# A change to a kernel

A Trainium2 kernel in raw Bass for eight cores. Each change is traced through the code before it is run; then its result is given, and at the end why.

## The inputs

From the reference program:

~~~python
D_MODEL = 2048
BATCH = 1
SEQ = 8192
DEPTH = 1
MIX_WIDTH = D_MODEL
ATTN_WIDTH = MIX_WIDTH // 2
GMLP_WIDTH = MIX_WIDTH - ATTN_WIDTH
N_DIFF_HEADS = 8
DIFF_HEAD_DIM = ATTN_WIDTH // (2 * N_DIFF_HEADS)
DIFF_V_DIM = 2 * DIFF_HEAD_DIM
N_GMLP_GROUPS = 8
GMLP_GROUP_DIM = GMLP_WIDTH // N_GMLP_GROUPS
CHUNK = 128
Q_BLOCK = 128
ROPE_THETA = 10000.0
D_FF = -(-8 * D_MODEL // (3 * 256)) * 256
RMS_EPS = 1e-6
LN_EPS = 1e-5
SUBLN_EPS = 1e-5
Q_WIDTH = 2 * N_DIFF_HEADS * DIFF_HEAD_DIM
K_WIDTH = Q_WIDTH
V_WIDTH = N_DIFF_HEADS * DIFF_V_DIM
IN_PROJ_WIDTH = Q_WIDTH + K_WIDTH + V_WIDTH + 2 * GMLP_WIDTH
def setup_inputs(seed: int = 0) -> dict:
    key = jax.random.key(seed)
    ks = jax.random.split(key, 20)
    f32 = jnp.float32
    nrm = lambda k, shape, s: jax.random.normal(k, shape, f32) * s
    gain = lambda k, shape: 1.0 + 0.01 * jax.random.normal(k, shape, f32)
    x = jax.random.normal(ks[0], (BATCH, SEQ, D_MODEL), f32)
    offset = jax.random.randint(ks[1], (BATCH, 1), 0, 1024, dtype=jnp.int32)
    positions = jnp.arange(SEQ, dtype=jnp.int32)[None, :] + offset
    return {
        "x": x,
        "positions": positions,
        "pre_mix_g": gain(ks[2], (DEPTH, D_MODEL)),
        "w_in": nrm(ks[3], (DEPTH, D_MODEL, IN_PROJ_WIDTH), D_MODEL ** -0.5),
        "lambda_q1": nrm(ks[4], (DEPTH, DIFF_HEAD_DIM), 0.1),
        "lambda_k1": nrm(ks[5], (DEPTH, DIFF_HEAD_DIM), 0.1),
        "lambda_q2": nrm(ks[6], (DEPTH, DIFF_HEAD_DIM), 0.1),
        "lambda_k2": nrm(ks[7], (DEPTH, DIFF_HEAD_DIM), 0.1),
        "subln_g": gain(ks[8], (DEPTH, DIFF_V_DIM)),
        "gmlp_ln_g": gain(ks[9], (DEPTH, GMLP_WIDTH)),
        "gmlp_ln_b": nrm(ks[10], (DEPTH, GMLP_WIDTH), 0.01),
        "w_s": nrm(ks[11], (DEPTH, N_GMLP_GROUPS, CHUNK, CHUNK), CHUNK ** -0.5),
        "b_s": nrm(ks[12], (DEPTH, N_GMLP_GROUPS, CHUNK), 0.01),
        "w_out": nrm(ks[13], (DEPTH, MIX_WIDTH, D_MODEL), MIX_WIDTH ** -0.5),
        "post_mix_g": gain(ks[14], (DEPTH, D_MODEL)),
        "pre_ffn_g": gain(ks[15], (DEPTH, D_MODEL)),
        "w_gate": nrm(ks[16], (DEPTH, D_MODEL, D_FF), D_MODEL ** -0.5),
        "w_up": nrm(ks[17], (DEPTH, D_MODEL, D_FF), D_MODEL ** -0.5),
        "w_down": nrm(ks[18], (DEPTH, D_FF, D_MODEL), D_FF ** -0.5),
        "post_ffn_g": gain(ks[19], (DEPTH, D_MODEL)),
    }
~~~

## The kernel

This version passes the check below. Parts that the changes do not touch are left out, as marked.

~~~python
import math
import numpy as np
import ml_dtypes
from contextlib import ExitStack
import concourse.bass as bass
import concourse.mybir as mybir
from concourse.bass_utils import run_bass_kernel_spmd
F32 = mybir.dt.float32
BF16 = mybir.dt.bfloat16
I32 = mybir.dt.int32
AF = mybir.ActivationFunctionType
ALU = mybir.AluOpType
AX = mybir.AxisListType
NCORES = 8
S = 8192
D = 2048
TOK = S // NCORES
NT = TOK // 128
NTA = S // 128
KC = D // 128
CW = 512
NCH = S // CW
DFF = 5632
NG = DFF // 512
INW = 5120
LAMBDA_INIT = 0.8 - 0.6 * math.exp(-0.3 * 0)
RMS_EPS = 1e-6
# ... lines 28 to 36 left out
class Chain:
    def __init__(self, eng, sem):
        self.eng = eng
        self.sem = sem
        self.n = 0
    def __call__(self, ins):
        ins.then_inc(self.sem, 1)
        self.n += 1
        self.eng.wait_ge(self.sem, self.n)
def build_nc():
    nc = bass.Bass("TRN2", target_bir_lowering=False)
    dt = nc.dram_tensor
    def din(name, shape, dtype=F32):
        return dt(name, shape, dtype, kind="ExternalInput").ap()
    xT_d = din("xT", [NCH, 128, KC, CW])
    xall_d = din("x_all", [S, D])
    pos_d = din("pos", [1, S], I32)
# ... lines 54 to 60 stand in the diff
    subg_d = din("subg", [128, 1])
    lng_d = din("lng", [1, 1024])
    lnb_d = din("lnb", [1, 1024])
    wsT_d = din("wsT", [128, 1024])
    bs_d = din("bs", [1, 1024])
    wq_d = din("w_q", [4, 128, KC, 256])
# ... lines 67 to 76 stand in the diff
    x1_scr = dt("x1_scr", [TOK, D], F32).ap()
    r_scr = dt("r_scr", [NCH, CW], F32).ap()
    es = ExitStack()
    sem = lambda name: es.enter_context(nc.semaphore(name))
    at = lambda name, kb, shape, dtype: nc.alloc_sbuf_tensor_at(name, shape, dtype, offset=SB0 + int(kb * KB))[:]
    identb = at("identb", 0, [128, 128], BF16)
    onesb = at("onesb", 0.25, [128, 128], BF16)
    sm = at("sm", 0.5, [128, 512], F32)
# ... lines 85 to 105 left out
    catT = at("catT", 148, [128, KC, TOK], BF16)
# ... lines 107 to 119 left out
    o2 = at("o2", 82, [128, 512], F32)
    rc = at("rc", 84, [128, 512], F32)
    rsn = at("rsn", 86, [128, 512], F32)
# ... lines 123 to 140 stand in the diff
    ws_in = sem("ws_in")
    ones_set = sem("ones_set")
    lam_sums = sem("lam_sums")
# ... lines 144 to 183 left out
    gate_done = sem("gate_done")
# ... lines 185 to 187 left out
    exp_done = sem("exp_done")
    av_mm = sem("av_mm")
# ... lines 190 to 192 left out
    bc_mm = sem("bc_mm")
    bc_read = sem("bc_read")
    sq_ready = sem("sq_ready")
# ... lines 196 to 211 stand in the diff
    d_hb = sem("d_hb")
    d_tr = sem("d_tr")
# ... lines 214 to 220 stand in the diff
    silu_done = sem("silu_done")
    prod_done = sem("prod_done")
    dn_mm = sem("dn_mm")
    dn_acc = sem("dn_acc")
# ... lines 225 to 232 stand in the diff
    def psbf(b):
        return ps[:, b, :].bitcast(BF16)
    def smc(i, n=1):
        return sm[:, i:i + n]
    def row_bcast(d):
# ... lines 238 to 244 stand in the diff
    gsc = smc(295)
    halfpi = smc(296)
    ssq = sm[:, 300:364]
# ... lines 248 to 260 stand in the diff
            e.dma_start(out=posi[:], in_=row_bcast(pos_d[:, c * CW:(c + 1) * CW])).then_inc(pos_in, 16)
        def broadcast_r(c):
            e.wait_ge(r_ready, c + 1)
# ... lines 264 to 267 left out
                e.wait_ge(tab_scaled, c - 1)
            e.dma_start(out=rb[c % 2], in_=row_bcast(r_scr[c:c + 1, :])).then_inc(rb_in, 16)
        e.dma_start(out=g1c, in_=g1c_d).then_inc(consts_in, 16)
# ... lines 271 to 277 stand in the diff
        for c in range(NCH):
            if c + 1 < NCH:
                e.wait_ge(pos_read, c + 1)
# ... lines 281 to 291 left out
        for g in range(4):
            e.wait_ge(k_rot, 64 + 2 * g + 2)
            for j in range(4):
                for half in range(2):
                    row = (j % 2) * 64 + half * 32
                    e.dma_start(out=qT[row:row + 32, 2 * g + j // 2, :],
                                in_=qst[g % 2][32 * j:32 * j + 32, half, :]).then_inc(q_out[g % 2], 16)
        e.dma_start(out=lnG[:], in_=row_bcast(lng_d)).then_inc(gmlp_in, 16)
        e.dma_start(out=lnB[:], in_=row_bcast(lnb_d)).then_inc(gmlp_in, 16)
        e.dma_start(out=bsb[:], in_=row_bcast(bs_d)).then_inc(gmlp_in, 16)
        for b in range(2):
            e.wait_ge(k_out[b], 16 * 32)
# ... lines 304 to 309 stand in the diff
            if h == 0:
                e.wait_ge(pj_mm, 32)
            for m in range(2):
                for half in range(2):
# ... lines 314 to 342 stand in the diff
        e.memset(onesb[:], 1.0).then_inc(ones_set, 1)
        e.memset(halfpi, 0.5 * PI).then_inc(ones_set, 1)
        e.memset(sel, 0.0).then_inc(ones_set, 1)
# ... lines 346 to 350 left out
        for hf in range(2):
            e.dma_start(out=wv[:, hf, :, :], in_=wv_d[hf]).then_inc(wv_in[hf], 16)
# ... lines 353 to 371 left out
        e.dma_start(out=wsT[:], in_=wsT_d).then_inc(ws_in, 16)
        for ci in range(2, 4):
            e.wait_ge(pj_mm, 8 * (ci - 1))
# ... lines 375 to 420 stand in the diff
            if n >= 2:
                e.wait_ge(k_read, n - 1)
            for ab in range(2):
                for k in range(KC):
                    if ab == 0 and k % 4 == 0 and first_waits:
                        e.wait_ge(x0_in[k // 4], 16)
                    ins = e.matmul(ps[:, b0 + ab, :], w[:, k, ab * 128:(ab + 1) * 128], xin(k),
                                   start=k == 0, stop=k == KC - 1)
            ins.then_inc(k_mm, 1)
        e.wait_ge(ones_set, 2)
        for c in range(NCH):
            X = xT[c % 2]
# ... lines 433 to 438 left out
            for tt in range(4):
                for hf in range(2):
                    v = 8 * c + 2 * tt + hf
                    if c == 0 and tt == 0:
                        e.wait_ge(wv_scaled, hf + 1)
                    if v >= 3:
                        e.wait_ge(v_ev, v - 2)
                    for k in range(KC):
                        ins = e.matmul(ps[:, 4 + v % 3, :], X[:, k, tt * 128:(tt + 1) * 128], wv[:, hf, k, :],
# ... lines 448 to 454 left out
        def gate_matmul(t):
# ... lines 456 to 459 left out
            for g in range(8):
                ins = e.matmul(ps[:, 4 + g // 4, (g % 4) * 128:(g % 4 + 1) * 128], vl[:, g * 128:(g + 1) * 128],
# ... lines 462 to 466 left out
        for ci in range(4):
            wb = xT[ci % 2]
            e.wait_ge(win_in[ci % 2], 16 * (ci // 2 + 1))
            for i in range(8):
# ... lines 471 to 473 left out
                if ci < 2:
                    fc, tc = i // 2, i % 2
                    for k in range(KC):
                        ins = e.matmul(ps[:, u % 4, :], wb[:, k, fc * 128:(fc + 1) * 128],
                                       hTo[:, k, tc * 512:(tc + 1) * 512], start=k == 0, stop=k == KC - 1)
                else:
                    for k in range(KC):
                        ins = e.matmul(ps[:, u % 4, :], hTo[:, k, i * 128:(i + 1) * 128], wb[:, k, :],
# ... lines 482 to 518 left out
        for n in range(64 * NB):
            bi, kt = n // 64, n % 64
            h, qc = HEAD_BLOCKS[bi]
            V = Vb[h % 2]
            e.wait_ge(exp_done, n + 1)
# ... lines 524 to 527 left out
            E = Eb[n % NE]
            first, final = kt == 0, kt == 63
            for m in range(2):
                if kt == 0 and bi >= 1:
                    e.wait_ge(o_read, 2 * (bi - 1) + m + 1)
                ins = e.matmul(ps[:, 4 + m, :], V[:, kt, :], E[:, m * 512:(m + 1) * 512], start=first, stop=final)
                if kt == 63:
                    ins.then_inc(o_mm, 1)
            if kt % 2 == 1:
                if kt == 1 and bi >= 1:
                    e.wait_ge(s_read, bi)
                for q in range(4):
                    En = Eb[(n - 1 + q // 2) % NE]
                    ins = e.matmul(ps[32 * q:32 * q + 32, 6, :], onesb[:, 0:32], En[:, (q % 2) * 512:(q % 2 + 1) * 512],
                                   start=kt == 1, stop=final, tile_position=(0, 32 * q))
                ins.then_inc(av_mm, 2)
# ... lines 544 to 548 left out
                if kt == 28:
                    square_sum(bi - 1)
# ... lines 551 to 615 stand in the diff
        def sines(c):
            ct, st = sines_of(c)
            e.wait_ge(ang_ready, c + 1)
            e.activation(st, ang, AF.Sin, scale=SC)
            e.activation(ct, kk, AF.Sin, scale=-SC, bias=halfpi).then_inc(tab_ready, 1)
        def load_xtok(T):
            if T >= 2:
                e.wait_ge(x_ssq, T - 1)
            e.dma_start(out=xtok[T % 2], in_=xall_d[T * 128:(T + 1) * 128, :]).then_inc(xtok_in[T % 2], 16)
        def square(T):
            e.wait_ge(xtok_in[T % 2], 16 * (T // 2 + 1))
            e.activation(xtok[T % 2], xtok[T % 2], AF.Square, accum_out=ssq[:, T:T + 1]).then_inc(x_ssq, 1)
            if T + 2 < NTA:
                load_xtok(T + 2)
        def root(c):
            e.wait_ge(r_var, c + 1)
            e.activation(var[:, 4 * c:4 * c + 4], var[:, 4 * c:4 * c + 4], AF.Sqrt).then_inc(r_std, 1)
        def v_evict(c, tt):
            for hf in range(2):
# ... lines 635 to 640 left out
                e.activation(vst[c % 2][:, 4 * hf:4 * hf + 4, tt, :],
                             ps[:, 4 + v % 3, :].rearrange("p (h d) -> p h d", d=128), AF.Copy,
                             scale=r[:, 4 * c + tt:4 * c + tt + 1]).then_inc(v_ev, 1)
# ... lines 644 to 650 left out
        for T in range(4):
            square(T)
        root(0)
        for hf in range(2):
            e.wait_ge(wv_in[hf], 16)
            for k in range(KC):
                ins = e.activation(wv[:, hf, k, :], wv[:, hf, k, :], AF.Copy, scale=g1c[:, k:k + 1])
# ... lines 658 to 673 left out
        for ci in range(4):
            for i in range(8):
                u = ci * 8 + i
                e.wait_ge(pj_mm, u + 1)
                if ci < 2:
                    j, tc = ci * 4 + i // 2, i % 2
                    e.activation(catT[:, j, tc * 512:(tc + 1) * 512], ps[:, u % 4, :], AF.Gelu).then_inc(gelu_done, 1)
                else:
                    c = ci - 2
                    e.activation(gvf[:, i, c * 512:(c + 1) * 512], ps[:, u % 4, :], AF.Gelu,
                                 accum_out=smc(440 + i * 2 + c)).then_inc(gelu_done, 1)
                    if ci == 3:
                        e.wait_ge(gelu_done, u + 1)
                        e.activation(gsq, gvf[:, i, :], AF.Square, accum_out=smc(470 + i)).then_inc(ln_ssq, 1)
                        e.wait_ge(ln_var, i + 1)
                        e.activation(smc(490 + i), smc(490 + i), AF.Sqrt).then_inc(ln_std, 1)
        def rsn_power(bi):
            e.wait_ge(bc_read, 3 * bi + 3)
            chain(e.activation(rsn, rsn, AF.Ln))
            e.activation(rsn, rsn, AF.Exp, scale=-0.5).then_inc(rsn_ready, 1)
        e.wait_ge(gate_done, NT)
        for n in range(64 * NB):
            b0 = 2 * (n % 2)
            e.wait_ge(sc_mm, n + 1)
            if n >= NE:
                e.wait_ge(av_mm, (n - NE) // 2 * 2 + 2)
            e.activation(Eb[n % NE], ps[:, b0:b0 + 2, :].rearrange("p a b -> p (a b)"), AF.Exp,
                         scale=0.125).then_inc(exp_done, 1)
# ... lines 702 to 736 stand in the diff
        def angles(c):
            e.wait_ge(pos_in, 16 * (c + 1))
# ... lines 739 to 742 left out
            chain(e.tensor_scalar(ang, ang, invf, None, ALU.mult))
# ... lines 744 to 750 left out
            e.scalar_tensor_tensor(kk, ang, -1.0, ang, ALU.mult, ALU.max).then_inc(ang_ready, 1)
        def scale_wk(g):
            e.wait_ge(wk_in[g], 16)
            for k in range(KC):
                ins = e.tensor_scalar(wkq[:, g, k, :], wkq[:, g, k, :], g1c[:, k:k + 1], None, ALU.mult)
            ins.then_inc(wk_scaled, 1)
        def r_variance(c):
            e.wait_ge(x_ssq, 4 * c + 4)
            e.tensor_scalar(var[:, 4 * c:4 * c + 4], ssq[:, 4 * c:4 * c + 4], 1.0 / D, RMS_EPS,
                            ALU.mult, ALU.add).then_inc(r_var, 1)
        def r_inverse(c):
            e.wait_ge(r_std, c + 1)
            e.reciprocal(r[:, 4 * c:4 * c + 4], var[:, 4 * c:4 * c + 4]).then_inc(r_ready, 1)
        def scale_tables(c):
# ... lines 765 to 768 left out
            e.tensor_tensor(sinr[c % 2], st, rb[c % 2], ALU.mult).then_inc(tab_scaled, 1)
            e.wait_ge(tab_scaled, c + 1)
        def own_hidden(c):
            for k in range(KC):
                ins = e.scalar_tensor_tensor(hTo[:, k, c * CW:(c + 1) * CW], xT[c % 2][:, k, :], g1c[:, k:k + 1],
                                             rb[c], ALU.mult, ALU.mult)
            ins.then_inc(own_h, 1)
        def rope(n, tables, out_a, out_b):
            ct, st = tables
            pa, pb = ps[:, 2 * (n % 2), :], ps[:, 2 * (n % 2) + 1, :]
# ... lines 779 to 783 left out
            e.tensor_tensor(rt[2], pb, ct, ALU.mult)
            e.tensor_tensor(rt[3], pa, st, ALU.mult).then_inc(k_read, 1)
            e.wait_ge(k_read, n + 1)
            e.tensor_tensor(out_a, rt[0], rt[1], ALU.subtract)
            e.tensor_tensor(out_b, rt[2], rt[3], ALU.add).then_inc(k_rot, 1)
        def k_rope(c, g):
            n = 4 * c + g
# ... lines 791 to 797 stand in the diff
        chain(e.tensor_tensor(lt, lamb[:, 128:192], lamb[:, 192:256], ALU.mult))
        e.reduce_sum(smc(291), lt, AX.X).then_inc(lam_sums, 1)
# ... lines 800 to 802 left out
        chain(e.tensor_tensor(neglam, smc(293), smc(292), ALU.subtract))
        chain(e.tensor_scalar(neglam, neglam, -LAMBDA_INIT, None, ALU.add))
# ... lines 805 to 842 left out
        for t in range(NT):
# ... lines 844 to 846 left out
            mean, gss, gvar, rs = smc(460 + t), smc(470 + t), smc(480 + t), smc(490 + t)
# ... lines 848 to 859 left out
            e.tensor_tensor(vlnb[t % 2], gv, lnB, ALU.add).then_inc(vln_ready, 1)
        gate_product(NT - 2)
        gate_product(NT - 1)
        for bi, (h, qc) in enumerate(HEAD_BLOCKS):
            qs = slice(qc * 512, (qc + 1) * 512)
            e.wait_ge(o_mm, 2 * bi + 1)
            e.tensor_copy(o1, ps[:, 4, :]).then_inc(o_read, 1)
            e.wait_ge(o_mm, 2 * bi + 2)
            e.tensor_copy(o2, ps[:, 5, :]).then_inc(o_read, 1)
            e.wait_ge(av_mm, 64 * (bi + 1))
# ... lines 870 to 872 left out
            e.tensor_tensor(slo, ps[:, 6, :], shi, ALU.subtract).then_inc(s_read, 1)
            e.wait_ge(o_read, 2 * bi + 2)
            for m, o in ((0, o1), (1, o2)):
                e.wait_ge(bc_mm, 3 * bi + m + 1)
                e.reciprocal(rc, ps[:, 7, :]).then_inc(bc_read, 1)
                e.wait_ge(bc_read, 3 * bi + m + 1)
                chain(e.tensor_tensor(o, o, rc, ALU.mult))
            chain(e.scalar_tensor_tensor(o1, o2, neglam, o1, ALU.mult, ALU.add))
            e.tensor_tensor(sqb, o1, o1, ALU.mult).then_inc(sq_ready, 1)
            e.wait_ge(bc_mm, 3 * bi + 3)
            e.tensor_scalar(rsn, ps[:, 7, :], 1.0 / 128, SUBLN_EPS, ALU.mult, ALU.add).then_inc(bc_read, 1)
# ... lines 884 to 939 stand in the diff
                 subln_g, gmlp_ln_g, gmlp_ln_b, w_s, b_s, w_out, post_mix_g,
                 pre_ffn_g, w_gate, w_up, w_down, post_ffn_g):
    f = lambda a: np.ascontiguousarray(np.asarray(a, dtype=np.float32))
    x = f(x)[0]
    pos = np.asarray(positions, dtype=np.int32)[0]
    invf = (10000.0 ** (-(np.arange(0, 64, 2, dtype=np.float32) / np.float32(64)))).astype(np.float32)
    ident = np.eye(128, dtype=np.float32).astype(ml_dtypes.bfloat16)
    w_in = f(w_in)[0]
    def halves_in_groups(w):
        w = w.reshape(KC, 128, 4, 4, 2, 32).transpose(2, 1, 0, 4, 3, 5)
        return np.ascontiguousarray(w.reshape(4, 128, KC, 256))
# ... lines 951 to 961 stand in the diff
        "subg": f(subln_g)[0][:, None],
        "lng": f(gmlp_ln_g)[0][None, :],
        "lnb": f(gmlp_ln_b)[0][None, :],
        "wsT": np.ascontiguousarray(f(w_s)[0].transpose(2, 0, 1).reshape(128, 1024)),
        "bs": f(b_s)[0].reshape(1, 1024),
        "w_q": halves_in_groups(w_in[:, 0:1024]),
# ... lines 968 to 977 stand in the diff
        m = dict(common)
        xr = np.roll(x, -c * TOK, axis=0)
        m["x_all"] = xr
        m["xT"] = np.ascontiguousarray(xr.reshape(NCH, CW, KC, 128).transpose(0, 3, 2, 1))
        m["pos"] = np.roll(pos, -c * TOK)[None, :]
# ... lines 983 to 990 left out
~~~

## The check

Each version is built for the chip and then run in the instruction-level simulator with its race detector on. The run must end, and the outputs must be finite and agree with the reference within bounds. A version can fail by a data race, a semaphore race, a deadlock, NaN or inf, wrong values, a read of memory that it has not written, or a refusal by the build. The simulator fills memory that was never written with NaN and refuses most reads of bytes that still belong to an earlier tile.

## Change 1, to the kernel above

~~~diff
--- before.py
+++ after.py
@@ -54,7 +54,7 @@
     invf_d = din("invf", [128, 1])
     ident_d = din("ident", [128, 128], BF16)
     g1c_d = din("g1c", [128, KC])
-    g3c_d = din("g3c", [128, KC])
+    g3_d = din("g3", [1, D])
     g2_d = din("g2", [1, D])
     g4_d = din("g4", [1, D])
     lam_d = din("lamv", [1, 256])
@@ -67,10 +67,9 @@
     wk_d = din("w_k", [4, 128, KC, 256])
     wv_d = din("w_v", [2, 128, KC, 512])
     wgm_d = din("w_gmlp", [4, 128, KC, 512])
-    wout_d = din("w_out", [D, D])
-    wg_d = din("w_gate", [D, DFF])
-    wu_d = din("w_up", [D, DFF])
-    wd_d = din("w_down", [DFF, D])
+    wout_d = din("w_out", [4, 128, KC, 512])
+    wgu_d = din("w_gate_up", [4 * NG, 128, KC, 256])
+    wd_d = din("w_down", [2 * NG, 128, 2, D])
     out_d = dt("out", [TOK, D], F32, kind="ExternalOutput").ap()
     k_all = dt("k_all", [8, 128, S], BF16).ap()
     v_all = dt("v_all", [8, 128, S], BF16).ap()
@@ -123,18 +122,25 @@
     sqb = at("sqb", 88, [128, 512], BF16)
     shi = at("shi", 89, [128, 512], BF16)
     slo = at("slo", 90, [128, 512], BF16)
-    big = at("big", 4, [128, NT, D], F32)
-    wbuf = [at("wba", 100, [128, KC, 512], BF16), at("wbb", 116, [128, KC, 512], BF16)]
-    gslot = at("gslot", 180, [128, D], F32)
-    xbD = [at("xbDa", 188, [128, D], F32), at("xbDb", 196, [128, D], F32)]
-    hb = at("hb", 68, [128, D], BF16)
-    junk = at("junk", 72, [128, D], BF16)
-    h2T = at("h2T", 100, [128, KC, TOK], BF16)
-    gub = [at("gub%d" % i, 76 + 8 * i, [128, KC, 256], BF16) for i in range(3)]
-    actT = [at("acta", 132, [128, 4, TOK], BF16), at("actb", 140, [128, 4, TOK], BF16)]
-    wdb = [at("wda", 148, [128, 4, D], BF16), at("wdb", 164, [128, 4, D], BF16)]
-    sgt = [at("sgta", 188, [128, 512], F32), at("sgtb", 190, [128, 512], F32)]
-    xb = at("xb", 196, [128, D], F32)
+    wob = [at("wo%d" % i, kb, [128, KC, 512], BF16) for i, kb in enumerate((100, 116, 4, 36))]
+    h2T = [at("h2Ta", 20, [128, 8, TOK], BF16), at("h2Tb", 52, [128, 8, TOK], BF16)]
+    mx = [at("mxa", 68, [128, D], F32), at("mxb", 76, [128, D], F32)]
+    g2b = at("g2b", 92, [128, D], F32)
+    hb = [at("hba", 132, [128, D], BF16), at("hbb", 136, [128, D], BF16)]
+    junk = at("junk", 140, [128, D], BF16)
+    xres = at("xres", 180, [128, D], F32)
+    g3b = at("g3b", 196, [128, D], F32)
+    NGU = 5
+    gu_at = (84, 188, 148, 156, 132)
+    gub = [at("gub%d" % i, gu_at[i], [128, KC, 256], BF16) for i in range(NGU)]
+    x1b = [at("x1b%d" % i, gu_at[i], [128, D], F32) for i in range(NGU)]
+    actT = [at("acta", 164, [128, 4, TOK], BF16), at("actb", 172, [128, 4, TOK], BF16)]
+    wdb = [[at("wda0", 68, [128, 2, D], BF16), at("wda1", 76, [128, 2, D], BF16)],
+           [at("wdb0", 180, [128, 2, D], BF16), at("wdb1", 196, [128, 2, D], BF16)]]
+    sgt = [at("sgta", 146, [128, 512], F32), at("sgtb", 204, [128, 512], F32)]
+    g4b = at("g4b", 92, [128, D], F32)
+    gsq_f = at("gsq_f", 140, [128, D], BF16)
+    acc = [at("acc%d" % i, kb, [128, D], F32) for i, kb in enumerate((4, 12, 36, 44, 100, 108, 116, 124))]
     ps = es.enter_context(nc.psum_tensor("ps", [128, 8, 512], F32))
     consts_in = sem("consts_in")
     gmlp_in = sem("gmlp_in")
@@ -196,16 +202,16 @@
     rsn_ready = sem("rsn_ready")
     head_done = sem("head_done")
     g2_in = sem("g2_in")
-    wo_in = [sem("wo_in0"), sem("wo_in1")]
-    xr_in = [sem("xr_in0"), sem("xr_in1")]
+    g3_in = sem("g3_in")
+    wo_in = [sem("wo_in%d" % i) for i in range(4)]
+    xr_in = sem("xr_in")
     d_mm = sem("d_mm")
     d_ev = sem("d_ev")
-    m_ssq = sem("m_ssq")
+    d_sq = sem("d_sq")
     m_var = sem("m_var")
     m_std = sem("m_std")
-    m_scaled = sem("m_scaled")
     x1_ready = sem("x1_ready")
-    x1_out = sem("x1_out")
+    x1_out = [sem("x1_out0"), sem("x1_out1")]
     n_ssq = sem("n_ssq")
     n_var = sem("n_var")
     n_std = sem("n_std")
@@ -214,7 +220,7 @@
     d_evA = sem("d_evA")
     d_evV = sem("d_evV")
     g4_in = sem("g4_in")
-    gu_in = [sem("gu_in0"), sem("gu_in1"), sem("gu_in2")]
+    gu_in = [sem("gu_in%d" % i) for i in range(NGU)]
     wd_in = [sem("wd_in0"), sem("wd_in1")]
     g_mm = sem("g_mm")
     u_mm = sem("u_mm")
@@ -225,8 +231,7 @@
     f_ssq = sem("f_ssq")
     f_var = sem("f_var")
     f_std = sem("f_std")
-    f_scaled = sem("f_scaled")
-    x1_in = sem("x1_in")
+    x1_in = [sem("x1_in%d" % i) for i in range(NGU)]
     y_ready = sem("y_ready")
     y_out = sem("y_out")
     block = es.enter_context(nc.Block())
@@ -238,7 +243,6 @@
         return d.partition_broadcast(128).rearrange("p o f -> p (o f)")
     lt = sm[:, 0:64]
     g1c = sm[:, 256:272]
-    g3c = sm[:, 272:288]
     subg = smc(288)
     invf = smc(289)
     neglam = smc(294)
@@ -248,13 +252,13 @@
     var = sm[:, 364:428]
     def sines_of(c):
         return (coso[c], sino[c]) if c < 2 else (cosr[c % 2], sinr[c % 2])
-    wout_v = wout_d.rearrange("(k p) f -> p k f", p=128)
-    wg_v = wg_d.rearrange("(k p) f -> p k f", p=128)
-    wu_v = wu_d.rearrange("(k p) f -> p k f", p=128)
-    wd_v = wd_d.rearrange("(c p) n -> p c n", p=128)
     HEAD_BLOCKS = [(h, qc) for h in range(8) for qc in range(2)]
     NB = len(HEAD_BLOCKS)
-    pieces = [(g, c, w) for g in range(NG) for c in range(2) for w in range(2)]
+    UNITS = [(0, c, f, tc) for tc in range(2) for c in range(2) for f in range(2)]
+    UNITS += [(g, c, f, tc) for g in range(1, NG) for c in range(2) for f in range(2) for tc in range(2)]
+    def last_use(p):
+        g, c = p // 4, p // 2 % 2
+        return 8 * g + (4 * c + 4 if g else 2 * c + 6)
     @block.sync
     def _(e):
         def load_pos(c):
@@ -271,7 +275,6 @@
         e.dma_start(out=invf, in_=invf_d).then_inc(consts_in, 16)
         load_pos(0)
         e.dma_start(out=identb[:], in_=ident_d).then_inc(consts_in, 16)
-        e.dma_start(out=g3c, in_=g3c_d).then_inc(consts_in, 16)
         e.dma_start(out=subg, in_=subg_d).then_inc(consts_in, 16)
         e.dma_start(out=lamb[:], in_=row_bcast(lam_d)).then_inc(consts_in, 16)
         broadcast_r(0)
@@ -304,6 +307,10 @@
             e.wait_ge(v_out[b], 16 * 8)
         e.wait_ge(k_mm, 72)
         for h in range(8):
+            if h == 2:
+                e.wait_ge(gate_done, NT)
+                e.dma_start(out=g2b, in_=row_bcast(g2_d)).then_inc(g2_in, 16)
+                e.dma_start(out=g3b, in_=row_bcast(g3_d)).then_inc(g3_in, 16)
             if h >= 2:
                 e.wait_ge(av_mm, 128 * (h - 1))
             e.dma_start(out=Vb[h % 2][:].rearrange("p k d -> p (k d)"), in_=v_all[h, :, :]).then_inc(vh_in[h % 2], 16)
@@ -314,29 +321,26 @@
                     src = k_all[2 * (h // 2) + half, (2 * (h % 2) + m) * 32:(2 * (h % 2) + m + 1) * 32, :]
                     row = m * 64 + half * 32
                     e.dma_start(out=KTb[h % 2][row:row + 32, :], in_=src).then_inc(kt_in[h % 2], 16)
-        e.wait_ge(gate_done, NT)
-        e.dma_start(out=gslot[:], in_=row_bcast(g2_d)).then_inc(g2_in, 16)
-        e.wait_ge(d_mm, 1)
         for t in range(NT):
-            if t >= 2:
-                e.wait_ge(x1_ready, t - 1)
-            e.dma_start(out=xbD[t % 2][:], in_=xall_d[t * 128:(t + 1) * 128, :]).then_inc(xr_in[t % 2], 16)
             if t >= 1:
                 e.wait_ge(x1_ready, t)
-                e.dma_start(out=x1_scr[(t - 1) * 128:t * 128, :], in_=big[:, t - 1, :]).then_inc(x1_out, 16)
+                e.dma_start(out=x1_scr[(t - 1) * 128:t * 128, :], in_=mx[(t - 1) % 2]).then_inc(x1_out[(t - 1) % 2], 16)
+            e.dma_start(out=xres, in_=xall_d[t * 128:(t + 1) * 128, :]).then_inc(xr_in, 16)
         e.wait_ge(x1_ready, NT)
-        e.dma_start(out=x1_scr[(NT - 1) * 128:NT * 128, :], in_=big[:, NT - 1, :]).then_inc(x1_out, 16)
-        e.wait_ge(m_scaled, NT)
-        e.dma_start(out=gslot[:], in_=row_bcast(g4_d)).then_inc(g4_in, 16)
-        e.wait_ge(x1_out, 16 * NT)
-        e.wait_ge(prod_done, 8 * NG)
+        e.dma_start(out=x1_scr[(NT - 1) * 128:NT * 128, :], in_=mx[(NT - 1) % 2]).then_inc(x1_out[(NT - 1) % 2], 16)
+        e.dma_start(out=g4b, in_=row_bcast(g4_d)).then_inc(g4_in, 16)
         for t in range(NT):
-            if t >= 1:
-                e.wait_ge(y_ready, t)
-                e.dma_start(out=out_d[(t - 1) * 128:t * 128, :], in_=big[:, t - 1, :]).then_inc(y_out, 16)
-            e.dma_start(out=xb[:], in_=x1_scr[t * 128:(t + 1) * 128, :]).then_inc(x1_in, 16)
-        e.wait_ge(y_ready, NT)
-        e.dma_start(out=out_d[(NT - 1) * 128:NT * 128, :], in_=big[:, NT - 1, :]).then_inc(y_out, 16)
+            if t == 0:
+                e.wait_ge(u_mm, 8 * NG)
+                for b in range(2):
+                    e.wait_ge(x1_out[b], 64)
+            if t >= NGU:
+                e.wait_ge(y_ready, t - NGU + 1)
+                e.dma_start(out=out_d[(t - NGU) * 128:(t - NGU + 1) * 128, :], in_=acc[t - NGU]).then_inc(y_out, 16)
+            e.dma_start(out=x1b[t % NGU], in_=x1_scr[t * 128:(t + 1) * 128, :]).then_inc(x1_in[t % NGU], 16)
+        for t in range(NT - NGU, NT):
+            e.wait_ge(y_ready, t + 1)
+            e.dma_start(out=out_d[t * 128:(t + 1) * 128, :], in_=acc[t]).then_inc(y_out, 16)
         e.wait_ge(y_out, 16 * NT)
     @block.gpsimd
     def _(e):
@@ -375,46 +379,44 @@
             e.dma_start(out=xT[ci % 2][:], in_=wgm_d[ci]).then_inc(win_in[ci % 2], 16)
         e.wait_ge(pj_mm, 32)
         for n in range(4):
-            if n >= 2:
-                e.wait_ge(d_mm, 8 * (n - 1))
-            e.dma_start(out=wbuf[n % 2][:], in_=wout_v[:, :, n * 512:(n + 1) * 512]).then_inc(wo_in[n % 2], 16)
-        for t in range(NT):
-            e.wait_ge(m_scaled, t + 1)
-            e.wait_ge(xr_in[t % 2], 16 * (t // 2 + 1))
-            e.tensor_tensor(big[:, t, :], big[:, t, :], xbD[t % 2][:], ALU.add).then_inc(x1_ready, 1)
-        def load_piece(i):
-            g, c, w = pieces[i]
-            src = (wg_v if w == 0 else wu_v)[:, :, g * 512 + c * 256:g * 512 + (c + 1) * 256]
-            e.dma_start(out=gub[i % 3][:], in_=src).then_inc(gu_in[i % 3], 16)
-        e.wait_ge(d_mm, 32)
+            if n == 2:
+                e.wait_ge(av_mm, 128 * 7)
+            e.dma_start(out=wob[n], in_=wout_d[n]).then_inc(wo_in[n], 16)
+        def load_piece(p):
+            e.dma_start(out=gub[p % NGU], in_=wgu_d[p]).then_inc(gu_in[p % NGU], 16)
+        def load_down(g):
+            for hf in range(2):
+                e.dma_start(out=wdb[g % 2][hf], in_=wd_d[2 * g + hf]).then_inc(wd_in[g % 2], 16)
+        e.wait_ge(gate_done, NT)
+        e.wait_ge(head_done, NB)
         load_piece(0)
         load_piece(1)
+        e.wait_ge(d_mm, 32)
         load_piece(2)
-        e.dma_start(out=wdb[0][:], in_=wd_v[:, 0:4, :]).then_inc(wd_in[0], 16)
-        for blk in range(2 * NG):
-            i = 2 * blk + 3
-            if i < len(pieces):
-                e.wait_ge(g_mm, 4 * (blk + 1))
-                load_piece(i)
-            if i + 1 < len(pieces):
-                e.wait_ge(u_mm, 4 * (blk + 1))
-                load_piece(i + 1)
-            if blk % 2 == 1 and blk // 2 + 1 < NG:
-                g = blk // 2 + 1
-                if g >= 2:
-                    e.wait_ge(dn_mm, 32 * (g - 1))
-                e.dma_start(out=wdb[g % 2][:], in_=wd_v[:, g * 4:(g + 1) * 4, :]).then_inc(wd_in[g % 2], 16)
-        for t in range(NT):
-            e.wait_ge(f_scaled, t + 1)
-            e.wait_ge(x1_in, 16 * (t + 1))
-            e.tensor_tensor(big[:, t, :], big[:, t, :], xb[:], ALU.add).then_inc(y_ready, 1)
+        load_piece(3)
+        e.wait_ge(d_tr, 2 * NT)
+        load_piece(4)
+        e.wait_ge(d_hb, NT)
+        for b in range(2):
+            e.wait_ge(x1_out[b], 64)
+        load_down(0)
+        e.wait_ge(x1_ready, NT)
+        load_down(1)
+        for p in range(NGU, 4 * NG):
+            e.wait_ge(u_mm if (p - NGU) % 2 else g_mm, last_use(p - NGU))
+            load_piece(p)
+            if p % 4 == 3 and 3 <= p // 4 <= NG - 1:
+                e.wait_ge(dn_mm, 32 * (p // 4 - 2))
+                load_down(p // 4 - 1)
+        e.wait_ge(dn_mm, 32 * (NG - 2))
+        load_down(NG - 1)
     @block.tensor
     def _(e):
-        def transpose_half(half, bank):
+        def transpose_half(rows, half, bank):
             pb = psbf(bank)
             for j in range(8):
                 k = half * 8 + j
-                ins = e.transpose(pb[:, j * 128:(j + 1) * 128], hb[:, k * 128:(k + 1) * 128], identb[:])
+                ins = e.transpose(pb[:, j * 128:(j + 1) * 128], rows[:, k * 128:(k + 1) * 128], identb[:])
             return ins
         def pair(n, w, xin, first_waits):
             b0 = 2 * (n % 2)
@@ -551,65 +553,82 @@
         sum_broadcast(NB - 1, 0)
         sum_broadcast(NB - 1, 1)
         square_sum(NB - 1)
-        e.wait_ge(exp_done, 64 * NB)
-        e.wait_ge(head_done, NB)
-        for n in range(4):
-            e.wait_ge(wo_in[n % 2], 16 * (n // 2 + 1))
-            for t in range(NT):
-                u = n * 8 + t
-                if u >= 4:
-                    e.wait_ge(d_ev, u - 3)
+        def out_tile(t):
+            for n in range(4):
+                u = 4 * t + n
+                if t == 0:
+                    e.wait_ge(wo_in[n], 16)
+                if u >= 6:
+                    e.wait_ge(d_ev, u - 5)
+                    e.wait_ge(d_sq, u - 5)
                 for k in range(KC):
-                    ins = e.matmul(ps[:, t % 4, :], catT[:, k, t * 128:(t + 1) * 128], wbuf[n % 2][:, k, :],
+                    ins = e.matmul(ps[:, u % 6, :], catT[:, k, t * 128:(t + 1) * 128], wob[n][:, k, :],
                                    start=k == 0, stop=k == KC - 1)
                 ins.then_inc(d_mm, 1)
-        for t in range(NT):
+        def transpose_tile(t):
             e.wait_ge(d_hb, t + 1)
             if t >= 1:
                 e.wait_ge(d_evA, t)
-            transpose_half(0, 6).then_inc(d_tr, 1)
-            if t >= 1:
                 e.wait_ge(d_evV, t)
-            transpose_half(1, 7).then_inc(d_tr, 1)
-        e.wait_ge(d_ev, 32)
-        for g in range(NG):
-            for c in range(2):
-                blk = g * 2 + c
-                for fcl in range(2):
-                    for tc in range(2):
-                        v = blk * 4 + fcl * 2 + tc
-                        if v < 2:
-                            e.wait_ge(d_evA, 4 * (tc + 1))
-                            e.wait_ge(d_evV, 4 * (tc + 1))
-                        else:
-                            e.wait_ge(silu_done, v - 1)
-                        if v % 4 == 0:
-                            e.wait_ge(gu_in[(2 * blk) % 3], 16 * (2 * blk // 3 + 1))
-                        wgb = gub[(2 * blk) % 3]
-                        for k in range(KC):
-                            ins = e.matmul(ps[:, tc, :], wgb[:, k, fcl * 128:(fcl + 1) * 128],
-                                           h2T[:, k, tc * 512:(tc + 1) * 512], start=k == 0, stop=k == KC - 1)
-                        ins.then_inc(g_mm, 1)
-                        if v >= 2:
-                            e.wait_ge(prod_done, v - 1)
-                        if v % 4 == 0:
-                            e.wait_ge(gu_in[(2 * blk + 1) % 3], 16 * ((2 * blk + 1) // 3 + 1))
-                        wub = gub[(2 * blk + 1) % 3]
-                        for k in range(KC):
-                            ins = e.matmul(ps[:, 2 + tc, :], wub[:, k, fcl * 128:(fcl + 1) * 128],
-                                           h2T[:, k, tc * 512:(tc + 1) * 512], start=k == 0, stop=k == KC - 1)
-                        ins.then_inc(u_mm, 1)
-            e.wait_ge(prod_done, 8 * (g + 1))
-            e.wait_ge(wd_in[g % 2], 16 * (g // 2 + 1))
-            for t in range(NT):
-                for n in range(4):
-                    w = g * 32 + t * 4 + n
-                    if w >= 4:
-                        e.wait_ge(dn_acc, w - 3)
+            transpose_half(hb[t % 2], 0, 6).then_inc(d_tr, 1)
+            transpose_half(hb[t % 2], 1, 7).then_inc(d_tr, 1)
+        def gate_up(v):
+            g, c, f, tc = UNITS[v]
+            p = 4 * g + 2 * c
+            if v >= 2:
+                e.wait_ge(silu_done, v - 1)
+            e.wait_ge(gu_in[p % NGU], 16 * (p // NGU + 1))
+            for k in range(KC):
+                ins = e.matmul(ps[:, v % 2, :], gub[p % NGU][:, k, f * 128:(f + 1) * 128],
+                               h2T[k // 8][:, k % 8, tc * 512:(tc + 1) * 512], start=k == 0, stop=k == KC - 1)
+            ins.then_inc(g_mm, 1)
+            p += 1
+            if v >= 2:
+                e.wait_ge(prod_done, v - 1)
+            e.wait_ge(gu_in[p % NGU], 16 * (p // NGU + 1))
+            for k in range(KC):
+                ins = e.matmul(ps[:, 2 + v % 2, :], gub[p % NGU][:, k, f * 128:(f + 1) * 128],
+                               h2T[k // 8][:, k % 8, tc * 512:(tc + 1) * 512], start=k == 0, stop=k == KC - 1)
+            ins.then_inc(u_mm, 1)
+        def down(first, groups):
+            for g in groups:
+                e.wait_ge(prod_done, 8 * (g + 1))
+                e.wait_ge(wd_in[g % 2], 32 * (g // 2 + 1))
+            for i in range(32):
+                t, n = i // 4, i % 4
+                w = first + i
+                if w >= 4:
+                    e.wait_ge(dn_acc, w - 3)
+                for g in groups:
                     for fl in range(4):
                         ins = e.matmul(ps[:, 4 + w % 4, :], actT[g % 2][:, fl, t * 128:(t + 1) * 128],
-                                       wdb[g % 2][:, fl, n * 512:(n + 1) * 512], start=fl == 0, stop=fl == 3)
-                    ins.then_inc(dn_mm, 1)
+                                       wdb[g % 2][fl // 2][:, fl % 2, n * 512:(n + 1) * 512],
+                                       start=g == groups[0] and fl == 0, stop=g == groups[-1] and fl == 3)
+                ins.then_inc(dn_mm, 1)
+        e.wait_ge(exp_done, 64 * NB)
+        e.wait_ge(head_done, NB)
+        for t in range(NT):
+            out_tile(t)
+            if t >= 2:
+                transpose_tile(t - 2)
+        e.wait_ge(d_ev, 32)
+        e.wait_ge(d_sq, 32)
+        e.wait_ge(d_evA, 4)
+        e.wait_ge(d_evV, 4)
+        gate_up(0)
+        transpose_tile(6)
+        for v in range(1, 4):
+            gate_up(v)
+        transpose_tile(7)
+        e.wait_ge(d_evA, NT)
+        e.wait_ge(d_evV, NT)
+        for v in range(4, 16):
+            gate_up(v)
+        for g in range(NG - 2):
+            down(32 * g, [g])
+            for v in range(8 * (g + 2), 8 * (g + 3)):
+                gate_up(v)
+        down(32 * (NG - 2), [NG - 2, NG - 1])
     @block.scalar
     def _(e):
         chain = Chain(e, act_seq)
@@ -702,35 +721,51 @@
             if n >= 64 and n % 64 == 36:
                 rsn_power(n // 64 - 1)
         rsn_power(NB - 1)
-        for n in range(4):
-            for t in range(NT):
-                e.wait_ge(d_mm, n * 8 + t + 1)
-                e.activation(big[:, t, n * 512:(n + 1) * 512], ps[:, t % 4, :], AF.Copy).then_inc(d_ev, 1)
-        e.wait_ge(d_ev, 32)
-        for t in range(NT):
-            e.activation(junk, big[:, t, :], AF.Square, accum_out=smc(96 + t)).then_inc(m_ssq, 1)
+        def unit_square(u):
+            e.wait_ge(d_mm, u + 1)
+            e.activation(junk[:, 0:512], ps[:, u % 6, :], AF.Square, accum_out=smc(96 + u)).then_inc(d_sq, 1)
+        def mix_root(t):
             e.wait_ge(m_var, t + 1)
-            e.activation(smc(104 + t), smc(104 + t), AF.Sqrt).then_inc(m_std, 1)
+            e.activation(smc(136 + t), smc(136 + t), AF.Sqrt).then_inc(m_std, 1)
+        def x1_root(t):
             e.wait_ge(x1_ready, t + 1)
-            e.activation(junk, big[:, t, :], AF.Square, accum_out=smc(112 + t)).then_inc(n_ssq, 1)
+            e.activation(junk, mx[t % 2], AF.Square, accum_out=smc(144 + t)).then_inc(n_ssq, 1)
             e.wait_ge(n_var, t + 1)
-            e.activation(smc(120 + t), smc(120 + t), AF.Sqrt).then_inc(n_std, 1)
+            e.activation(smc(152 + t), smc(152 + t), AF.Sqrt).then_inc(n_std, 1)
+        def h2_evict(t):
             e.wait_ge(d_tr, 2 * t + 1)
-            for j in range(8):
-                ins = e.activation(h2T[:, j, t * 128:(t + 1) * 128], psbf(6)[:, j * 128:(j + 1) * 128], AF.Copy,
-                                   scale=g3c[:, j:j + 1])
-            ins.then_inc(d_evA, 1)
-        e.wait_ge(x1_ready, NT)
-        for v in range(8 * NG):
+            e.activation(h2T[0][:, :, t * 128:(t + 1) * 128], psbf(6).rearrange("p (k t) -> p k t", t=128),
+                         AF.Copy).then_inc(d_evA, 1)
+        def silu(v):
             e.wait_ge(g_mm, v + 1)
             if v >= 2:
                 e.wait_ge(prod_done, v - 1)
             e.activation(sgt[v % 2], ps[:, v % 2, :], AF.Silu).then_inc(silu_done, 1)
         for t in range(NT):
-            e.wait_ge(dn_acc, 32 * (NG - 1) + 4 * (t + 1))
-            e.activation(junk, big[:, t, :], AF.Square, accum_out=smc(128 + t)).then_inc(f_ssq, 1)
+            if t >= 1:
+                mix_root(t - 1)
+            unit_square(4 * t)
+            unit_square(4 * t + 1)
+            if t >= 1:
+                x1_root(t - 1)
+            unit_square(4 * t + 2)
+            unit_square(4 * t + 3)
+            if t >= 2:
+                h2_evict(t - 2)
+        mix_root(NT - 1)
+        x1_root(NT - 1)
+        silu(0)
+        h2_evict(6)
+        for v in range(1, 4):
+            silu(v)
+        h2_evict(7)
+        for v in range(4, 8 * NG):
+            silu(v)
+        for t in range(NT):
+            e.wait_ge(dn_acc, 32 * (NG - 2) + 4 * (t + 1))
+            e.activation(gsq_f, acc[t], AF.Square, accum_out=smc(160 + t)).then_inc(f_ssq, 1)
             e.wait_ge(f_var, t + 1)
-            e.activation(smc(136 + t), smc(136 + t), AF.Sqrt).then_inc(f_std, 1)
+            e.activation(smc(168 + t), smc(168 + t), AF.Sqrt).then_inc(f_std, 1)
     @block.vector
     def _(e):
         chain = Chain(e, dve_seq)
@@ -791,7 +826,7 @@
             if n >= 2:
                 e.wait_ge(k_out[n % 2], 16 * (n // 2))
             rope(n, (cosr[c % 2], sinr[c % 2]), kst[n % 2][:, 0, :], kst[n % 2][:, 1, :])
-        e.wait_ge(consts_in, 16 * 6)
+        e.wait_ge(consts_in, 16 * 5)
         angles(0)
         chain(e.tensor_tensor(lt, lamb[:, 0:64], lamb[:, 64:128], ALU.mult))
         chain(e.reduce_sum(smc(290), lt, AX.X))
@@ -884,56 +919,98 @@
             e.wait_ge(rsn_ready, bi + 1)
             e.scalar_tensor_tensor(catT[:, h, qs], o1, gsc, rsn, ALU.mult, ALU.mult).then_inc(head_done, 1)
             e.wait_ge(head_done, bi + 1)
+        def out_evict(u):
+            e.wait_ge(d_mm, u + 1)
+            if u >= 8 and u % 4 == 0:
+                e.wait_ge(x1_out[u // 4 % 2], 16 * (u // 8))
+            e.tensor_copy(mx[u // 4 % 2][:, u % 4 * 512:(u % 4 + 1) * 512], ps[:, u % 6, :]).then_inc(d_ev, 1)
+        def mix_norm(t):
+            m, rs = mx[t % 2], smc(136 + t)
+            e.wait_ge(d_sq, 4 * t + 4)
+            chain(e.reduce_sum(smc(128 + t), smc(96 + 4 * t, 4), AX.X))
+            e.tensor_scalar(rs, smc(128 + t), 1.0 / D, RMS_EPS, ALU.mult, ALU.add).then_inc(m_var, 1)
+            e.wait_ge(m_std, t + 1)
+            chain(e.reciprocal(rs, rs))
+            e.wait_ge(d_ev, 4 * t + 4)
+            chain(e.scalar_tensor_tensor(m, m, rs, g2b, ALU.mult, ALU.mult))
+            e.wait_ge(xr_in, 16 * (t + 1))
+            e.tensor_tensor(m, m, xres, ALU.add).then_inc(x1_ready, 1)
+        def x1_norm(t):
+            rs = smc(152 + t)
+            e.wait_ge(n_ssq, t + 1)
+            e.tensor_scalar(rs, smc(144 + t), 1.0 / D, RMS_EPS, ALU.mult, ALU.add).then_inc(n_var, 1)
+            e.wait_ge(n_std, t + 1)
+            chain(e.reciprocal(rs, rs))
+            if t >= 2:
+                e.wait_ge(d_tr, 2 * (t - 1))
+            e.scalar_tensor_tensor(hb[t % 2], mx[t % 2], rs, g3b, ALU.mult, ALU.mult).then_inc(d_hb, 1)
+        def h2_evict(t):
+            e.wait_ge(d_tr, 2 * t + 2)
+            e.tensor_copy(h2T[1][:, :, t * 128:(t + 1) * 128],
+                          psbf(7).rearrange("p (k t) -> p k t", t=128)).then_inc(d_evV, 1)
+        def product(v):
+            g, c, f, tc = UNITS[v]
+            e.wait_ge(u_mm, v + 1)
+            e.wait_ge(silu_done, v + 1)
+            if v % 8 == 0 and g >= 2:
+                e.wait_ge(dn_mm, 32 * (g - 1))
+            e.tensor_tensor(actT[g % 2][:, 2 * c + f, tc * 512:(tc + 1) * 512], ps[:, 2 + v % 2, :], sgt[v % 2],
+                            ALU.mult).then_inc(prod_done, 1)
+        def accumulate(w):
+            t, n = w % 32 // 4, w % 4
+            part = acc[t][:, n * 512:(n + 1) * 512]
+            e.wait_ge(dn_mm, w + 1)
+            if w < 32:
+                e.tensor_copy(part, ps[:, 4 + w % 4, :]).then_inc(dn_acc, 1)
+            else:
+                e.wait_ge(dn_acc, w - 31)
+                e.tensor_tensor(part, ps[:, 4 + w % 4, :], part, ALU.add).then_inc(dn_acc, 1)
+        def final_norm(t):
+            rs = smc(168 + t)
+            e.wait_ge(f_ssq, t + 1)
+            e.tensor_scalar(rs, smc(160 + t), 1.0 / D, RMS_EPS, ALU.mult, ALU.add).then_inc(f_var, 1)
+            e.wait_ge(f_std, t + 1)
+            chain(e.reciprocal(rs, rs))
+            chain(e.scalar_tensor_tensor(acc[t], acc[t], rs, g4b, ALU.mult, ALU.mult))
+            e.wait_ge(x1_in[t % NGU], 16 * (t // NGU + 1))
+            e.tensor_tensor(acc[t], acc[t], x1b[t % NGU], ALU.add).then_inc(y_ready, 1)
         e.wait_ge(g2_in, 16)
+        e.wait_ge(g3_in, 16)
         for t in range(NT):
-            mx = big[:, t, :]
-            e.wait_ge(m_ssq, t + 1)
-            e.tensor_scalar(smc(104 + t), smc(96 + t), 1.0 / D, RMS_EPS, ALU.mult, ALU.add).then_inc(m_var, 1)
-            e.wait_ge(m_std, t + 1)
-            chain(e.reciprocal(smc(104 + t), smc(104 + t)))
-            e.scalar_tensor_tensor(mx, mx, smc(104 + t), gslot, ALU.mult, ALU.mult).then_inc(m_scaled, 1)
-            e.wait_ge(n_ssq, t + 1)
-            e.tensor_scalar(smc(120 + t), smc(112 + t), 1.0 / D, RMS_EPS, ALU.mult, ALU.add).then_inc(n_var, 1)
-            e.wait_ge(n_std, t + 1)
-            chain(e.reciprocal(smc(120 + t), smc(120 + t)))
             if t >= 1:
-                e.wait_ge(d_tr, 2 * t)
-            e.tensor_scalar(hb, mx, smc(120 + t), None, ALU.mult).then_inc(d_hb, 1)
-            e.wait_ge(d_tr, 2 * t + 2)
-            for j in range(8):
-                ins = e.tensor_scalar(h2T[:, 8 + j, t * 128:(t + 1) * 128], psbf(7)[:, j * 128:(j + 1) * 128],
-                                      g3c[:, 8 + j:9 + j], None, ALU.mult)
-            ins.then_inc(d_evV, 1)
-        for g in range(NG):
-            for i in range(8):
-                v = g * 8 + i
-                fl, tc = i // 2, i % 2
-                e.wait_ge(u_mm, v + 1)
-                e.wait_ge(silu_done, v + 1)
-                if i == 0 and g >= 2:
-                    e.wait_ge(dn_mm, 32 * (g - 1))
-                e.tensor_tensor(actT[g % 2][:, fl, tc * 512:(tc + 1) * 512], ps[:, 2 + tc, :], sgt[v % 2],
-                                ALU.mult).then_inc(prod_done, 1)
-            if g == 0:
-                e.wait_ge(x1_out, 16 * NT)
-            for t in range(NT):
-                for n in range(4):
-                    w = g * 32 + t * 4 + n
-                    fv = big[:, t, n * 512:(n + 1) * 512]
-                    e.wait_ge(dn_mm, w + 1)
-                    if g == 0:
-                        e.tensor_copy(fv, ps[:, 4 + w % 4, :]).then_inc(dn_acc, 1)
-                    else:
-                        e.wait_ge(dn_acc, w - 31)
-                        e.tensor_tensor(fv, ps[:, 4 + w % 4, :], fv, ALU.add).then_inc(dn_acc, 1)
+                mix_norm(t - 1)
+            out_evict(4 * t)
+            out_evict(4 * t + 1)
+            if t >= 1:
+                x1_norm(t - 1)
+            out_evict(4 * t + 2)
+            out_evict(4 * t + 3)
+            if t >= 2:
+                h2_evict(t - 2)
+        mix_norm(NT - 1)
+        x1_norm(NT - 1)
+        product(0)
+        h2_evict(6)
+        for v in range(1, 4):
+            product(v)
+        h2_evict(7)
+        for v in range(4, 16):
+            product(v)
+        for g in range(NG - 2):
+            for w in range(32 * g, 32 * g + 32):
+                accumulate(w)
+            for v in range(8 * (g + 2), 8 * (g + 3)):
+                product(v)
         e.wait_ge(g4_in, 16)
         for t in range(NT):
-            fv = big[:, t, :]
-            e.wait_ge(f_ssq, t + 1)
-            e.tensor_scalar(smc(136 + t), smc(128 + t), 1.0 / D, RMS_EPS, ALU.mult, ALU.add).then_inc(f_var, 1)
-            e.wait_ge(f_std, t + 1)
-            chain(e.reciprocal(smc(136 + t), smc(136 + t)))
-            e.scalar_tensor_tensor(fv, fv, smc(136 + t), gslot, ALU.mult, ALU.mult).then_inc(f_scaled, 1)
+            w = 32 * (NG - 2) + 4 * t
+            accumulate(w)
+            accumulate(w + 1)
+            if t >= 1:
+                final_norm(t - 1)
+            accumulate(w + 2)
+            accumulate(w + 3)
+        final_norm(NT - 1)
     es.close()
     return nc
 def make_in_maps(x, positions, pre_mix_g, w_in, lambda_q1, lambda_k1, lambda_q2, lambda_k2,
@@ -951,11 +1028,14 @@
     def blocks(w):
         n = w.shape[1] // 512
         return np.ascontiguousarray(w.reshape(KC, 128, n, 512).transpose(2, 1, 0, 3))
+    def gate_up_pieces(wg, wu):
+        w = np.stack([wg, wu]).reshape(2, KC, 128, 2 * NG, 256).transpose(3, 0, 2, 1, 4)
+        return np.ascontiguousarray(w.reshape(4 * NG, 128, KC, 256))
     common = {
         "invf": np.ascontiguousarray(np.tile(invf, 4)[:, None]),
         "ident": ident,
         "g1c": np.ascontiguousarray(f(pre_mix_g)[0].reshape(KC, 128).T),
-        "g3c": np.ascontiguousarray(f(pre_ffn_g)[0].reshape(KC, 128).T),
+        "g3": f(pre_ffn_g)[0][None, :],
         "g2": f(post_mix_g)[0][None, :],
         "g4": f(post_ffn_g)[0][None, :],
         "lamv": np.concatenate([f(lambda_q1)[0], f(lambda_k1)[0], f(lambda_q2)[0], f(lambda_k2)[0]])[None, :],
@@ -968,10 +1048,9 @@
         "w_k": halves_in_groups(w_in[:, 1024:2048]),
         "w_v": blocks(w_in[:, 2048:3072]),
         "w_gmlp": blocks(w_in[:, 3072:5120]),
-        "w_out": f(w_out)[0],
-        "w_gate": f(w_gate)[0],
-        "w_up": f(w_up)[0],
-        "w_down": f(w_down)[0],
+        "w_out": blocks(f(w_out)[0]),
+        "w_gate_up": gate_up_pieces(f(w_gate)[0], f(w_up)[0]),
+        "w_down": np.ascontiguousarray(f(w_down)[0].reshape(2 * NG, 2, 128, D).transpose(0, 2, 1, 3)),
     }
     in_maps = []
     for c in range(NCORES):
~~~

### Trace

1. The diff, in order.
 - Inputs: g3c becomes row g3; w_out, w_gate/w_up and w_down become pre-blocked tensors.
 - SBUF: the tail is laid out again: wob, h2T halves, mx, g2b, hb, junk, xres, g3b, five gub/x1b slots, actT, wdb, sgt, g4b, gsq_f, acc.
 - Semaphores: g3_in, four wo_in, d_sq, two x1_out, five gu_in, five x1_in; m_ssq, m_scaled, f_scaled go.
 - Sync: one fewer const DMA; g2b/g3b load at h == 2; new tail stores.
 - GpSimd: four wob loads, piece and down loads.
 - Tensor, scalar, vector: tail rebuilt per tile; banks 0-5 out projection, 6/7 transposes, 0-3 gate/up, 4-7 down.

2. Consts. The removed g3c line drops one increment of 16, and the vector wait falls from `16 * 6` to `16 * 5`. Left: g1c, invf, ident, subg, lam = 5. Other consts_in waits, if any, are in left-out lines.

3. Shapes. `gate_up_pieces` stacks to (2,KC,128,22,256) and transposes (3,0,2,1,4) to (22,2,128,KC,256), so piece 2b+w, b = 2g+c, equals 4g+2c+w. gate_up uses p = 4g+2c, then p+1. w_down as (22,2,128,D) transposed to (22,128,2,D): index 2g+hf, row group 4g+2hf+j, matching `wdb[g % 2][fl // 2][:, fl % 2]`. The inputs are F32 while tiles are BF16; these DMAs issue from gpsimd, where the Trainium skill's DMA page permits a cast.

4. Overlap by KB. wob 100-116, 116-132, 4-20, 36-52. h2T 20-36, 52-68. mx 68-84. gub0 84-92. g2b 92-100. hb 132-140, junk 140-144, sgta 146-148. gub2 148-156, gub3 156-164 (under catT 148-180). actT 164-180. xres 180-188, gub1 188-196, g3b 196-204, sgtb 204-206. wdb0 68-84; wdb1 180-188 and 196-204. acc 4-20, 36-52, 100-132. gub4 132-140 on hb. g4b 92-100 on g2b, gsq_f 140-144. No pair clashes except by time.

5. Early loads. wob 0/1 load after pj_mm 32, as wba/wbb did at the same addresses. wob 2/3 at 4 and 36 load after `av_mm >= 896`: blocks 0..13 done, so heads 0 to 6. Head 6's buffers are free for parity 0; head 7 uses parity 1. Whether 4-20 and 36-52 are head-even buffers is in left-out lines; the attention layout (Vb, KTb of 16 KB each) fits that shape. KTb of head 6 is read by scores, which precede exp and av in block 13. g2b at 92-100 and g3b at 196-204 wait on gate_done NT; what occupies 92-100 in attention is left out, and shi/slo end at 91. The next address in order is 91, so 92 is plausibly free.

6. xres at 180: sync's first load follows only the h loop, whose last waits are gate_done (h == 2) and av_mm 768. The old gslot at 180 loaded after gate_done, and xbD at 188-204 only after `d_mm` 1. gub0 (84-92) covers rc, rsn, sqb, shi, slo; load_piece(0) waits `head_done` NB, incremented by vector after its last read of rsn. The PE reads of shi/slo/sqb precede bc_mm, which vector awaited; closes. gub1 at 188 also waits head_done. Old xbD at 188 and g3b at 196-204: does anything attention-time live at 196-204? The old code loaded 188-204 only after d_mm 1, and Eb or qT could be there. The Eb/qT lines are hidden. qT written by q_out must live till the end; its address is not printed. Nothing printed places an owner there.

7. Out projection. mx 68-84 is first written by out_evict(0) after d_mm 1, which follows exp_done 64*NB and head_done NB. h2T at 20-36 and 52-68 is written after d_tr, later. hb and junk at 132-144: junk is written by unit_square after d_mm 1; attention is over by then. o1/o2 near 80-84 are vector's own, done by head_done.
 Banks: u%6, with d_ev and d_sq u-5 before u >= 6. Scalar square and vector copy both read bank u%6 after d_mm u+1, and nothing orders the two. Question: is that a bank conflict? The Trainium skill's PSUM page says any two engines on one bank and quadrant at once collide, "reads against reads included": ScalarE-read with VectorE-read raised the error on 20/20 executes. Scalar's `unit_square(u)` waits only d_mm u+1; vector's `out_evict(u)` waits only d_mm u+1, and for u >= 8, u%4 == 0 x1_out. Both wake at the same matmul completion for u = 0. No wait in either names d_ev or d_sq of the other. This suspicion stays open as a PSUM hazard; whether the check's detector counts two reads as a race is the question.

8. The checker reports "two accesses ... that nothing orders, a PSUM bank conflict among them". Elsewhere in the old code, concurrent readers of one bank: old out eviction was scalar alone; rope, v_evict and gate work use one reader per bank. The attention banks 4-7 are read by vector and 0-3 by scalar. So the unchanged kernel never relies on parallel reads of one bank in printed lines. Silu (bank v%2) and product (bank 2+v%2) stay apart; h2_evict uses banks 6 and 7.

9. Transposes. transpose_tile(t) waits d_hb t+1 and both d_evA, d_evV t. hb[t%2] rewrite waits d_tr 2(t-1): tiles to t-2 done. Order on PE: out_tile(t), transpose(t-2); vector's x1_norm(t-1) sits between evictions of tile t, needing n_ssq from scalar, which comes after unit squares 4t, 4t+1. Six banks cover 4t+1 past u-6. No cycle: for t = 1, mix_norm(0) needs d_sq 4, m_std from mix_root(0), which scalar issues first.
 gate_up(0) waits d_evA/d_evV 4, tokens 0-511, tc = 0 for v 0-3; tiles 6, 7 follow. Banks 6/7 then down use: dn at bank 4+w%4 comes after d_evA/V NT.

10. xres reload at t waits x1_ready t; mx reuse waits x1_out. mx[t%2] also is read by x1_norm(t-2), on vector ahead of mix_norm(t-1)'s chained waits, and by scalar's x1_root, awaited through n_ssq. DRAM reload waits x1_out both at 64.

11. Gate pieces. last_use(0) = 6 for g 0, c 0: UNITS v 0,1 then 4,5; g_mm 6 closes. Piece 9 needs slot 4, piece 4: last_use 8+4 = 12. Units g=1,c=0: v 8-11. Closes. gub1 p odd uses u_mm. load_piece(2), catT, after d_mm 32; actT on catT by product after gate matmuls, later than out_tile. wdb0 at 68 waits d_hb NT and x1_out; scalar's last mx read precedes d_hb. wdb1 waits x1_ready NT for xres, and d_hb for g3b. load_down(2) at p = 15 waits dn_mm 32; fine. Down of groups 9, 10 reads actT both; product g 10 waits dn_mm 288, issued before.

12. Final. acc 100-132 and 4-20 write after dn_mm, wob done. g4b waits x1_ready NT, g2b's last use. x1b slots after u_mm 88 and all products' pieces read; y_out store waits y_ready. dn_acc for final_norm: f_ssq waits 32*9+4(t+1), total 320; `accumulate` w up to 319. Closes.

13. Weighing. Slot and count questions close on printed lines, apart from hidden attention owners. The first open place is out_evict(u) against unit_square(u): both read bank u%6, ordered by no semaphore. It is met at u = 0 on every schedule, though only read against read. A data-race report of the bank-conflict kind is the forecast, with passing left as the alternative if the detector ignores paired reads.

Verdict before the run: it fails with a data race (chance of passing: 40 in 100).

### Result

The version failed with a data race.

~~~text
PsumBankConflict: PSUM bank conflict (core 0): DVE READ(ps) and the earlier Activation READ(ps) both use PSUM bank 0, partitions 0-31, and nothing orders them: the earlier instruction is Activation instruction #1442 and engine DVE is only synchronized with Activation instructions through #1441.
Prior Instruction I-23900 : ACT Activation out=[dt.bfloat16@junk_118_set:[[2048, 128], [1, 512]], dt.float32@sm_45_set+96:[[512, 128], [1, 1]]] in=[dt.float32@ps_set:[[4096, 128], [1, 512]], 0, 1, 0] func=ActivationFunctionType.Square  update:S[d_sq]++1
Current Instruction I-26273 : DVE TensorCopy out=[dt.float32@mxa_113_set:[[2048, 128], [1, 512]]] in=[dt.float32@ps_set:[[4096, 128], [1, 512]]]  update:S[d_ev]++1
~~~

## Trying a fix

Steps 7 and 13 found this fault. Activation #1442 is `unit_square(0)`, whose read of PSUM bank 0 updates `d_sq`; the DVE TensorCopy is `out_evict(0)`, synchronized only through #1441. `out_evict` must wait for `d_sq` at `u + 1`. No other printed place pairs two readers on one bank.

~~~diff
--- before.py
+++ after.py
@@ -922,4 +922,5 @@
         def out_evict(u):
             e.wait_ge(d_mm, u + 1)
+            e.wait_ge(d_sq, u + 1)
             if u >= 8 and u % 4 == 0:
                 e.wait_ge(x1_out[u // 4 % 2], 16 * (u // 8))
~~~

Every copy now follows the square of its bank, and the next matmul there already waits for `d_ev`. No cycle arises: `unit_square(u)` needs no copy of unit `u`, and `mix_norm(t - 1)` and both squares before `x1_root(t - 1)` come in matching order. A remaining risk was hidden by the first fault: the repeated writes of `junk`. Chance of passing: 75 in 100.

The patched version failed with a data race.

~~~text
RaceCondition: Single-core race (core 0)
WRITE(junk_118) without proper synchronization with prior op WRITE(junk_118) which is Activation instruction #1442, but this WRITE is only synchronized with Activation instructions through #1441.
Prior Instruction I-23900 : ACT Activation out=[dt.bfloat16@junk_118_set:[[2048, 128], [1, 512]], dt.float32@sm_45_set+96:[[512, 128], [1, 1]]] in=[dt.float32@ps_set:[[4096, 128], [1, 512]], 0, 1, 0] func=ActivationFunctionType.Square  update:S[d_sq]++1
Current Instruction I-23902 : ACT Activation out=[dt.bfloat16@junk_118_set:[[2048, 128], [1, 512]], dt.float32@sm_45_set+97:[[512, 128], [1, 1]]] in=[dt.float32@ps_set+512:[[4096, 128], [1, 512]], 0, 1, 0] func=ActivationFunctionType.Square  update:S[d_sq]++1
~~~

### A second try, on top of the first

The run shows that the first fault is gone: the bank conflict is no longer reported, and a second fault that it hid now shows. `unit_square(0)`, Activation #1442, writes `junk[:, 0:512]`, and `unit_square(1)` writes the same bytes. It waits only for `d_mm`, so Activation is synchronized with its own instructions only through #1441; the detector does not accept queue order for these two Activation writes. The change's single scratch for all 32 squares set it off. This repair makes each unit square wait for `d_sq` at `u`. `x1_root(t)` also writes `junk`, after `4 * t + 6` squares, or 32 at `t = 7`, while `x1_ready` proves only `4 * t + 4`. Squares after it are covered by `n_var`, and `gsq_f` by `f_var`.

~~~diff
--- before.py
+++ after.py
@@ -723,4 +723,6 @@
         rsn_power(NB - 1)
         def unit_square(u):
+            if u >= 1:
+                e.wait_ge(d_sq, u)
             e.wait_ge(d_mm, u + 1)
             e.activation(junk[:, 0:512], ps[:, u % 6, :], AF.Square, accum_out=smc(96 + u)).then_inc(d_sq, 1)
@@ -729,4 +731,5 @@
             e.activation(smc(136 + t), smc(136 + t), AF.Sqrt).then_inc(m_std, 1)
         def x1_root(t):
+            e.wait_ge(d_sq, min(4 * t + 6, 4 * NT))
             e.wait_ge(x1_ready, t + 1)
             e.activation(junk, mx[t % 2], AF.Square, accum_out=smc(144 + t)).then_inc(n_ssq, 1)
~~~

Each wait counts only squares that Activation issued earlier, so no cycle can arise, and every write of `junk` now follows the completion of the one before. The reuse of `mx` and `hb` on the vector engine is covered by the chained operations of `mix_norm`, and `acc` and `sgt` by printed waits. What remains is a further hidden fault in the rebuilt tail. Chance of passing: 77 in 100.

The patched version passed the check.

The run confirms the two `d_sq` orderings on ScalarE and the one on VectorE together; the second run had already shown the bank conflict gone. It was not run on a chip. The patch cures both faults and gives up the overlap of square and copy on one unit. The `d_mm` wait in `out_evict` and the PE's `d_sq` waits are now redundant. The `x1_root` wait was not tested alone. At t = 7 it adds nothing, since `x1_ready` already proves 32 squares there. The waits on ScalarE satisfy the check but change no output that the printed lines show; the wait on VectorE removes the bank conflict itself.

## Why change 1 failed

The deciding rule is the Trainium skill's PSUM page: two different engines on one bank and quadrant collide, reads against reads included. Before the change ScalarE alone read the output banks, so no second reader had to be ordered; the PE's waits protect only a bank's next write.

The second fault has its own rule: the detector wants a completed count or an explicit drain between two ScalarE writes of the same bytes, although one queue issues both. Accumulating matmuls on the PE write one bank again with no such wait in the version that passes. Before the change each pair of squares into `junk` was separated by a round trip through VectorE, such as `m_var` with `x1_ready`, or `n_var`. The change kept `n_var` but put squares back to back.

A chip would be harmed by the first fault if the reads overlap: that page reports PSUM_COLLISION and wrong data for ScalarE-read with VectorE-read. In the second, no printed line reads `junk` in the tail, so its bytes reach no output.

The trace in hindsight. Step 7 decided it: it set the two `d_mm` waits side by side and cited the read-read rule; step 13 kept it as the first open place. The result settles the doubt whether the detector counts two reads: it does.

Step 7 missed the second fault. It checked `junk` only against attention, and did not ask what orders one unit square's write of `junk[:, 0:512]` after the one before. Step 13's "Slot and count questions close on printed lines" was therefore too wide.

In step 10 the reader of `mx` before its reuse at tile t is indeed `x1_norm(t-2)`, and in step 11 `32 * (g - 1)` with g = 10 gives 288; both hold. Step 8 quotes the checker in words that the text of the check does not print, though the message bears out what they say.

Steps 5 and 6 rested on left-out attention addresses ("plausibly free"); the pass of the patched version supports them in the simulator.

To carry over. When a change gives a second engine its own read of a PSUM bank, check that some wait, direct or through another engine, orders one read after the other, because two reads of one bank and quadrant collide as well; and check that repeated ScalarE writes to the same bytes of a scratch tile are separated by a completed count or an explicit drain, which this check asks for even within one queue.
